# A change to a kernel

A Trainium2 kernel in Tile. Each change is traced through the code before it is run; then its result is given, and at the end why.

## The inputs

From the reference program:

~~~python
D_MODEL = 2048
BATCH = 1
SEQ = 256
DEPTH = 2
N_A_LAYERS = max(DEPTH // 2, 1)
N_B_LAYERS = DEPTH - N_A_LAYERS
SSM_EXPAND = 2
D_INNER = SSM_EXPAND * D_MODEL
SSM_HEAD_DIM = 64
SSM_HEADS = D_INNER // SSM_HEAD_DIM
SSM_GROUPS = 8
D_STATE = 128
D_CONV = 4
CHUNK = 128
GN = SSM_GROUPS * D_STATE
CONV_DIM = D_INNER + 2 * GN
D_IN_PROJ = D_INNER + CONV_DIM + SSM_HEADS
ATT_HEAD_DIM = 64
ATT_HEADS = D_MODEL // ATT_HEAD_DIM
KV_HEADS = 4
Q_PER_KV = ATT_HEADS // KV_HEADS
Q_WIDTH = ATT_HEADS * ATT_HEAD_DIM
KV_WIDTH = KV_HEADS * ATT_HEAD_DIM
WINDOW = 128
ROT_DIM = ATT_HEAD_DIM // 4
ROPE_THETA = 500000.0
ALPHA = (2.0 * DEPTH) ** 0.25
BETA = (8.0 * DEPTH) ** -0.25
EPS = 1e-5
kernel_name = "yoco_mamba2_swa_sink_hybrid"
~~~

The reference program's inputs, by name, type and shape:

~~~text
x: float32 [1, 256, 2048]
positions: int32 [1, 256]
ln_g: float32 [2, 2048]
ln_b: float32 [2, 2048]
a_w_in: float32 [1, 2048, 10304]
a_conv_w: float32 [1, 4, 6144]
a_conv_b: float32 [1, 6144]
a_dt_bias: float32 [1, 64]
a_log: float32 [1, 64]
a_d: float32 [1, 64]
a_norm_w: float32 [1, 4096]
a_w_out: float32 [1, 4096, 2048]
kv_w: float32 [2048, 512]
kv_b: float32 [512]
b_w_in: float32 [1, 2048, 4096]
b_q_bias: float32 [1, 2048]
b_sinks: float32 [1, 32]
b_w_out: float32 [1, 2048, 2048]
~~~

## The kernel

This version passes the check below. Parts that the changes do not touch are left out, as marked.

~~~python
import math
from contextlib import ExitStack
import concourse.bass as bass
import concourse.tile as tile
from concourse import mybir
from concourse._compat import with_exitstack
F32 = mybir.dt.float32
F32R = mybir.dt.float32r
BF16 = mybir.dt.bfloat16
I32 = mybir.dt.int32
U32 = mybir.dt.uint32
AF = mybir.ActivationFunctionType
ALU = mybir.AluOpType
AX = mybir.AxisListType
P = 128
S = 256
D = 2048
KT = D // P
NG = 8
DI = 4096
KT2 = DI // P
NHD = 64
EPS = 1e-5
NR, NH, NL = 6, 4, 4
AHEAD = 2
TD, CB0 = 5, 8
NF = 3
FIRST = [("wr", 1)] * 4 + [("yz", 1)] + [("e", 2)] * 2 + [("xr", 5)] + [("rb", 1)] * 2
def _order():
    steps = {0: (0, 1), 2: (1, 3), 14: (3, 16)}
    o = []
    for k in range(KT):
        if k in steps:
            o.append((0, *steps[k]))
        o += [(i + 1, k, k + 1) for i in range(NF)]
    return o
FILL = [26, 12]
SPLIT = 17
AGAIN = 5
FW = 256 + NF * 128 + 64
XK_AT = [15, 16, 17, 18]
ZPRI = 200
PRE = 1
CPRI = 0
OUT_AT = [[], [6, 7, 8, 9]] + [[4, 6, 8, 9]] * 5 + [[7]]
BLOCKS = list(range(10))
BLOCKS0 = [6, 7, 8, 0, 1, 2, 3, 4, 5, 9]
CB_AT, TR_AT, Y_AT, NSM = 4, 7, 9, 7
NPT = 6
B_ORDER = [("q", 0), ("g", 0), ("q", 1), ("g", 1), ("o", 0), ("q", 2), ("g", 2), ("o", 1),
           ("q", 3), ("g", 3), ("o", 2), ("o", 3)]
RES_AT = [1, 2, 3, 4, 9, 10, 11, 12]
ALPHA = (2.0 * 2) ** 0.25
NEG = -1.0e30
TWO_PI = 2.0 * math.pi
CW1 = 6.28125
CW2 = 0.00193500518798828125
CW3 = TWO_PI - CW1 - CW2
ROUND = 12582912.0
QUANT = 1536.0
PC_CONV = 0
PC_D = PC_CONV + 48 * 5
PC_NW = PC_D + 32
PC_DTB = PC_NW + 32
PC_ALOG = PC_DTB + 1
PC_END = PC_ALOG + 1
@with_exitstack
def trunk(ctx: ExitStack, tc: tile.TileContext, A: dict, out: bass.AP, dbg=None):
    nc = tc.nc
    PSUM = bass.MemoryType.PSUM
    def pool(name, bufs=1, side=None, space=None, stack=ctx):
        kw = {"space": space} if space is not None else {}
        return stack.enter_context(
            tc.tile_pool(name=name, bufs=bufs, side=side, reuse_waits="tile", **kw)
        )
    cst = pool("cst")
    wp = pool("wp")
    mm_ps = pool("mm_ps", space=PSUM)
    ax_ps = pool("ax_ps", space=PSUM)
    dram = pool("dram", space=bass.MemoryType.DRAM)
    uid = [0]
    def nm(s):
        uid[0] += 1
        return f"{s}_{uid[0]}"
    def mm_tile():
        return mm_ps.tile([P, 512], F32, tag="mm", name=nm("mm"), bufs=4)
    def ax_tile():
        return ax_ps.tile([P, 512], F32, tag="ax", name=nm("ax"), bufs=4)
    cc = cst.tile([P, 896], F32, tag="cc", name="cc")
    ident = cc[:, 0:128]
    ones = cc[:, 128:256]
    mask_ssd = cc[:, 256:640]
    tri, anti = cc[:, 256:384], cc[:, 640:768]
    mask_a0 = cc[:, 768:896]
    pc = cst.tile([P, PC_END], F32, tag="pc", name="pc")
    eps_t = cst.tile([P, 1], F32, tag="eps", name="eps_t")
    nc.gpsimd.memset(eps_t[:], EPS)
    class Unit:
        __slots__ = ("h", "l", "parts")
        def tile(self, part, k):
            for a, k0, k1 in self.parts[part]:
                if k0 <= k < k1:
                    return a[:, (k - k0) * P : (k - k0 + 1) * P]
    WHOLE = [(0, 0, KT)]
    BROKEN = [[(0, 0, 1), (144, 1, KT)], [(1968, 0, 1), (16, 1, KT)]]
    BROKEN2 = [[(0, 0, 2), (272, 2, KT)], [(1840, 0, 2), (16, 2, KT)]]
    def new_unit(places):
        u = Unit()
        u.parts = []
        for tag, n, pl in (("wh", NH, places[0]), ("wl", NL, places[1])):
            t = wp.tile([P, 2112], F32R, tag=tag, name=nm(tag), bufs=n)
            u.parts.append([(t[:, o : o + (k1 - k0) * P], k0, k1) for o, k0, k1 in pl])
        u.h, u.l = u.parts[0][0][0], u.parts[1][0][0]
        return u
    def load_half(u, src, c, n=1):
        raw = wp.tile([P, 1024], F32, tag="wr", name=nm("wr"), bufs=NR)
        w = 1024 // n
        for i in range(n):
            nc.sync.dma_start(raw[:, i * w : (i + 1) * w], src[:, c * 1024 + i * w : c * 1024 + (i + 1) * w])
        return raw
    def split_half(u, raw, c, pin=False, pin_h=False):
        for (h, k0, k1), (l, _, _) in zip(*u.parts):
            a, b = max(k0, 8 * c), min(k1, 8 * c + 8)
            if a < b:
                sl = slice((a - k0) * P, (b - k0) * P)
                v = raw[:, (a - 8 * c) * P : (b - 8 * c) * P]
                m = nc.scalar.activation(h[:, sl], v, AF.Copy)
                if pin_h:
                    tc.keep_in_program_order(m)
                m = nc.vector.tensor_tensor(l[:, sl], v, h[:, sl].bitcast(F32), ALU.subtract)
                if pin:
                    tc.keep_in_program_order(m)
    def load_unit(src, places, pin=False, pin_h=False, n=(1, 1)):
        u = new_unit(places)
        raws = [load_half(u, src, c, n[c]) for c in range(2)]
        for c in range(2):
            split_half(u, raws[c], c, pin, pin_h)
        return u
    def load_first():
        us = [new_unit([WHOLE, WHOLE]) for _ in range(NF)]
        raws = []
        for tag, n in FIRST:
            if tag == "xr":
                buf = xr_t
            elif tag == "wr":
                buf = wp.tile([P, 1024], F32, tag="wr", name=nm("first"), bufs=NR)
            else:
                w, bufs = {"rb": (1024, 2), "e": (1536, 2), "yz": (1024, 1)}[tag]
                buf = ap.tile([P, w], F32, tag=tag, name=nm("first"), bufs=bufs)
            raws += [buf[:, i * FW : i * FW + FW] for i in range(n)]
        for k, raw in enumerate(raws):
            nc.sync.dma_start(raw, A["first"][:, k, :])
            parts = [(xH(k, k + 1)[:, 0, :], xL(k, k + 1)[:, 0, :], raw[:, :S])]
            for i, u in enumerate(us):
                ks = slice(k * P, k * P + P)
                parts.append((u.h[:, ks], u.l[:, ks], raw[:, S + i * P : S + i * P + P]))
            for dh, dl, v in parts:
                nc.scalar.activation(dh, v, AF.Copy)
                nc.vector.tensor_tensor(dl, v, dh.bitcast(F32), ALU.subtract)
        return us, raws
    srcs = []
    def wo_srcs(name, j):
        return [A[name][j * 4 + i] for i in range(4)]
    for g in range(NG):
        for b in range(10):
            srcs.append(A["wa"][g * 10 + b])
            if g > 0 and b in OUT_AT[g]:
                srcs.append(A["wo"][(g - 1) * 4 + OUT_AT[g].index(b)])
        if g > 0:
            srcs += [A["wo"][(g - 1) * 4 + i] for i in range(len(OUT_AT[g]), 4)]
    srcs += wo_srcs("wo", NG - 1) + [A["wkv"][i] for i in range(4)]
    places = {}
    for what, j in B_ORDER:
        if what == "g":
            places.update({len(srcs) + i: BROKEN2 if (i, j) == (1, 0) else BROKEN for i in range(4)})
        srcs += wo_srcs({"q": "wq", "g": "wg", "o": "wb"}[what], j)
    units = []
    used = [0]
    def load_next(n, pin=False, pin_h=True):
        for _ in range(n):
            if len(units) == 4:
                nc.sync.dma_start(cc[:], A["cc"])
            for i in [i for i, n in enumerate(XK_AT) if n == len(units)]:
                v = xr[:, i % 2, i // 2 * 1024 : i // 2 * 1024 + 1024]
# ... lines 185 to 194 left out
    def next_unit(behind=False):
        load_next(min(used[0] + 1 + AHEAD, len(srcs)) - len(units), behind, not behind)
        used[0] += 1
        return units[used[0] - 1]
    def mac(ps, ah, al, bh, bl, first, last, pin=False):
        for a, b, i in ((ah, bh, 0), (ah, bl, 1), (al, bh, 2)):
            m = nc.tensor.matmul(ps, a, b, start=first and i == 0, stop=last and i == 2)
            if pin:
                tc.keep_in_program_order(m)
    pending = []
    def later(n, fn):
        pending.append([n, fn])
    def tick():
        ready = []
        for it in list(pending):
            it[0] -= 1
            if it[0] <= 0:
                pending.remove(it)
                ready.append(it[1])
        for fn in ready:
            fn()
    def drain():
        while pending:
            tick()
    xp = pool("xp", side="right")
    xr_t = xp.tile([P, 2 * D + 120], F32, tag="xr", name="xr")
# ... lines 221 to 225 left out
    class Split:
        def __init__(self, name, first, at0, at1):
            gap = (at1 - at0) % 256 // 4
            t = ap.tile([P, KT * S + 64 + S], F32R, tag=name, name=name)
            a = at0 // 4
            b = a + first * S + gap
            self.again = t[:, b + (KT - first) * S : b + (KT - first) * S + S]
            self.first = first
            self.parts = [
                t[:, a : a + first * S].rearrange("p (k s) -> p k s", s=S),
                t[:, b : b + (KT - first) * S].rearrange("p (k s) -> p k s", s=S),
            ]
        def __call__(self, k0, k1):
            i = int(k0 >= self.first)
            assert i or k1 <= self.first
            o = self.first * i
            return self.parts[i][:, k0 - o : k1 - o, :]
    xH = Split("xH", 1, 0, 192)
    xL = Split("xL", 1, 64, 192)
    def pinned(m, pin):
        if pin:
            tc.keep_in_program_order(m)
    def out_unit(aH, aL, h, u, nb, first, rms=None, pin=False, c0=0, c1=512, add=None):
        ps = mm_tile()[:, : c1 - c0]
        hs = slice(h * P, (h + 1) * P)
        if add is not None:
            for i in range(2):
                pinned(nc.tensor.matmul(ps, add[0], add[1 + i], start=i == 0, stop=False), pin)
        for k in range(4):
            ks = slice(k * 512 + c0, k * 512 + c1)
            pinned(nc.tensor.matmul(ps, aH[:, k, hs], u.h[:, ks], start=k == 0 and add is None, stop=False), pin)
            pinned(nc.tensor.matmul(ps, aL[:, k, hs], u.h[:, ks], start=False, stop=False), pin)
            pinned(nc.tensor.matmul(ps, aH[:, k, hs], u.l[:, ks], start=False, stop=k == 3), pin)
        v = xr[:, h, nb * 512 + c0 : nb * 512 + c1]
        if add is not None:
# ... lines 261 to 267 left out
    def out_last(aH, aL, behind, add):
        us = []
        for nb in range(4):
            us.append(next_unit())
            out_unit(aH, aL, 0, us[nb], nb, False)
            behind(0, nb)
        for nb in range(4):
            n = 256 if nb == 3 else 512
            for c0 in range(0, 512, n):
                ps = out_unit(aH, aL, 1, us[nb], nb, False, None, True, c0, c0 + n, add if nb == 3 and c0 else None)
                behind(1, nb, c0, c0 + n, ps)
    def narrow(ps, u, k0, k1, pin=False, again=False):
        for k in range(k0, k1):
            ks = slice(k * P, (k + 1) * P)
            h, l = [x.again if again and k == 0 else x(k, k + 1)[:, 0, :] for x in (xH, xL)]
            mac(ps[:, :S], u.h[:, ks], u.l[:, ks], h, l, k == 0, k == KT - 1, pin)
    def first_products():
        zero = ap.tile([P, S], F32, tag="zz", name="zero", bufs=4)
# ... lines 286 to 289 left out
        nc.sync.dma_start(pc[:], A["pc"])
        pss = [mm_tile() for _ in range(NF + 1)]
        ps = ax_tile()
        def fill(n):
            while n > 0:
                m = min(n, 4)
                tc.keep_in_program_order(nc.tensor.matmul(
                    ps[:].rearrange("p (a b) -> p a b", a=4)[:, :m, :], zero, zero.unsqueeze(1).to_broadcast([P, m, P]),
                    start=True, stop=True,
                ))
                n -= m
        fill(FILL[0])
        for what in _order():
            if what is None:
                fill(FILL[1])
                continue
            i, k0, k1 = what
            if i:
                narrow(pss[i], us[i - 1], k0, k1, True)
                continue
            for k in range(k0, k1):
                for h in range(2):
                    tc.keep_in_program_order(
                        nc.tensor.matmul(
                            pss[0][64 * h : 64 * h + 64, :P], raws[k][:, S + NF * P :], raws[k][:, h * P : (h + 1) * P],
                            start=k == 0, stop=k == KT - 1,
                        )
                    )
        return pss
    dtx = ap.tile([P, 2, NHD], F32, tag="dtx", name="dtx")
    rtk = ap.tile([P, 2, 2 * NHD], F32, tag="rtk", name="rtk")
    rscr = dram.tile([P, S], F32, tag="rscr", name="rscr")
    dt_ended = []
    def make_dt(ps):
        f = [ap.tile([P, S], F32, tag="sm", name=nm("f"), bufs=NSM) for _ in range(5)]
        u, e, rec, z, w, q, dt, da = [x[:, i * P : (i + 1) * P] for x in f[:4] for i in range(2)]
        bias = pc[:, PC_DTB : PC_DTB + 1]
        aneg = ap.tile([P, 1], F32, tag="aneg", name="aneg")
# ... lines 328 to 341 left out
        def second():
            ops = nc.vector
            for d in (13.0, 11.0, 9.0, 7.0, 5.0, 3.0):
                tc.keep_in_program_order(ops.scalar_tensor_tensor(q, q, 1.0 / d, w, ALU.add, ALU.mult))
            tc.keep_in_program_order(ops.scalar_tensor_tensor(q, q, 1.0, z, ALU.add, ALU.mult))
            tc.keep_in_program_order(ops.scalar_tensor_tensor(dt, u, 0.0, q, ALU.max, ALU.add))
            return third
        def third():
# ... lines 350 to 362 left out
            tot = ap.tile([P, 2], F32, tag="tot", name="tot")
            c = nc.scalar.copy(tot[64:128, :], sums[0:64, :, P - 1])
            tc.keep_in_program_order(c)
            for k in range(2):
# ... lines 367 to 371 left out
            for h in range(2):
                r, t = slice(64 * h, 64 * h + 64), slice(h * P, (h + 1) * P)
                nc.scalar.dma_start(rscr[0:64, t], sums[r, 0, :])
                nc.scalar.dma_start(rscr[64:128, t], z[r])
            return sums, dt, f[3]
        return first, second
    def turn_dt(sums, dt, q):
        pt = ax_tile()
        for i, v in enumerate((sums[:, 0, :], sums[:, 1, :], dt)):
            nc.tensor.transpose(pt[:, i * P : (i + 1) * P], v, ident)
        nc.scalar.copy(
            rtk[:].rearrange("p c (k h) -> p k c h", k=2),
            pt[:, :256].rearrange("p (k c h) -> p k c h", k=2, c=2),
# ... lines 385 to 393 left out
    def conv_silu(ps, t, dst):
        def w(i):
            c = PC_CONV + t * 5 + i
            return pc[:, c : c + 1]
        a = ap.tile([P, S], F32, tag="cv", name=nm("cv"), bufs=3)
# ... lines 399 to 410 left out
    def scale_x(i):
        v = xr[:, i % 2, i // 2 * 1024 : i // 2 * 1024 + 1024]
        tc.keep_in_program_order(nc.scalar.activation(v, v, AF.Copy, scale=ALPHA))
    def load_decay(g, hf):
        rb = ap.tile([P, 4, S], F32, tag="rb", name=nm("rb"), bufs=2)
# ... lines 416 to 426 left out
    def load_low(g):
        el = ap.tile([P, 4, S], F32, tag="el", name=nm("el"), bufs=1)
        rows = rscr[64 + g * 8 : 64 + g * 8 + 8, :].rearrange("(i r) q -> r i q", r=2)
        for r in range(2):
            m = (nc.gpsimd if g == 1 else nc.sync).dma_start(
                el[64 * r : 64 * r + 64, :, :], rows[r].partition_broadcast(64)
            )
            if g == 0:
                tc.keep_in_program_order(m)
        els[g] = el
    def sum_decay(g, hf, first=0, last=4):
        rb = rbs[g, hf]
        h0 = g * 8 + hf * 4
        if first == 0:
            es[g, hf] = ap.tile([P, 4, 384], F32, tag="e", name=nm("e"), bufs=2)
        e = es[g, hf]
        for h in range(first, last):
            for c, cols in ((0, slice(0, 256)), (1, slice(256, 384))):
                m = nc.scalar.activation(
                    e[:, h, cols], rb[:, h, c * P :], AF.Relu, scale=-1.0, bias=rtk[:, c, h0 + h : h0 + h + 1]
# ... lines 447 to 449 left out
    def exp_decay(g, hf):
        e = es[g, hf]
        exps[g, hf] = nc.scalar.activation(e[:], e[:], AF.Exp, scale=-1.0).ins
# ... lines 453 to 456 left out
    def in_b(g, ps):
        gs[g].bt = ap.tile([P, S], F32, tag="bt", name=nm("bt"), bufs=1)
        conv_silu(ps, g * 6, gs[g].bt[:])
    def in_c(g, ps):
        gs[g].ct = ap.tile([P, S], F32, tag="ct", name=nm("ct"), bufs=1)
        conv_silu(ps, g * 6 + 1, gs[g].ct[:])
    def in_xs(g, i, ps):
        xs = ap.tile([P, S], F32, tag="sm", name=nm("xs"), bufs=NSM)
        conv_silu(ps, g * 6 + 2 + i, xs[:])
        gs[g].__dict__.setdefault("xs", {})[i] = xs
    def in_z(g, i, ps):
        z = ap.tile([P, S], F32, tag="zz", name=nm("z"), bufs=4)
        with tc.high_priority(ZPRI):
            nc.scalar.activation(z[:], ps[:, :S], AF.Tanh, scale=0.5)
            nc.vector.scalar_tensor_tensor(z[:], z[:], 1.0, ps[:, :S], ALU.add, ALU.mult)
        gs[g].__dict__.setdefault("z", {})[i] = z
    def cb(g):
        st = gs[g]
        cbm = ap.tile([P, 384], F32, tag="cbm", name=nm("cbm"), bufs=1)
        ps = ax_tile()
        nc.tensor.matmul(ps[:, :256], st.bt[:, :128], st.ct[:], start=True, stop=True)
        nc.tensor.matmul(ps[:, 256:384], st.bt[:, 128:], st.ct[:, 128:], start=True, stop=True)
        nc.vector.tensor_tensor(cbm[:], ps[:, :384], mask_ssd, ALU.mult)
        st.cbm = cbm
    def by_cb(g, hf):
        e = es[g, hf]
        nc.vector.tensor_tensor(e[:], e[:], gs[g].cbm[:].unsqueeze(1).to_broadcast([P, 4, 384]), ALU.mult)
    def tr(g):
        st = gs[g]
        st.xd = {}
        for k in range(2):
            ps = ax_tile()
            for i in (2 * k, 2 * k + 1):
                for c in range(2):
                    o = (i % 2) * S + c * P
                    nc.tensor.transpose(ps[:, o : o + P], st.xs[i][:, c * P : (c + 1) * P], ident)
            for i in (2 * k, 2 * k + 1):
                o = (i % 2) * S
                xd = ap.tile([P, 2, 2, 64], F32, tag="xd", name=nm("xd"), bufs=4)
                hh = g * 8 + 2 * i
                m = nc.vector.tensor_tensor(
                    xd[:], ps[:, o : o + S].rearrange("p (c h d) -> p c h d", c=2, h=2),
                    dtx[:, :, hh : hh + 2].unsqueeze(3).to_broadcast([P, 2, 2, 64]), ALU.mult,
                )
                pinned(m, g == 0)
                st.xd[i] = xd
    def ymm(g):
        st = gs[g]
        st.yz = ap.tile([P, 4, S], F32, tag="yz", name=nm("yz"), bufs=1)
        for k in range(2):
            ps = ax_tile()
            for i in (2 * k, 2 * k + 1):
                o = (i % 2) * S
                xd = st.xd[i]
                for c in range(2):
                    cols = slice(o + c * P, o + S)
                    for r in range(2):
                        e = es[g, i // 2][:, 2 * (i % 2) + r, :]
                        nc.tensor.matmul(
                            ps[64 * r : 64 * r + 64, cols], xd[:, c, r, :], e[:, 256:] if c else e[:, :256],
                            start=c == 0, stop=c == 1,
                        )
            two = slice(2 * k, 2 * k + 2)
            nc.vector.tensor_tensor(
                st.yz[:, two, :], ps[:].rearrange("p (i q) -> p i q", i=2), els[g][:, two, :], ALU.mult
            )
            for i in (2 * k, 2 * k + 1):
# ... lines 524 to 526 left out
    def gate(g, i):
# ... lines 528 to 530 left out
        q = ap.tile([P, S], F32, tag="sm", name=nm("sq"), bufs=NSM)
# ... lines 532 to 536 left out
        if i == 0:
            st.y = (
                yp.tile([P, 4, S], F32R, tag="yH", name=nm("yH"), bufs=2),
                yp.tile([P, 4, S], F32R, tag="yL", name=nm("yL"), bufs=2),
# ... lines 541 to 547 left out
    def norm(g):
        st = gs[g]
        ps = ax_tile()
        for h in range(2):
            nc.tensor.matmul(
                ps[:, h : h + 1], st.ss[:, h * P : (h + 1) * P], ones[:, 0:1], start=True, stop=True
            )
        r = yp.tile([P, 32], F32, tag="rms", name=nm("r"), bufs=2)
        r, v, w = [r[:, i : i + 2] for i in (0, 8, 16)]
        if g == 0:
            ops = nc.vector
            ops.tensor_scalar(v, ps[:, :2], 1.0 / 2048.0, EPS, ALU.mult, ALU.add)
            pinned(
                ops.tensor_scalar(r.bitcast(I32), v.bitcast(I32), -0.5, float(0x5F3759DF), ALU.mult, ALU.add), True
            )
            for _ in range(3):
                pinned(ops.tensor_tensor(w, r, r, ALU.mult), True)
                pinned(ops.scalar_tensor_tensor(w, w, -0.5, v, ALU.mult, ALU.mult), True)
                m = ops.scalar_tensor_tensor(r, w, 1.5, r, ALU.add, ALU.mult)
                pinned(m, True)
            rooted.append(m.ins)
        else:
# ... lines 570 to 617 left out
    def out_units(g, nbs):
        for nb in nbs:
            u = next_unit()
            for h in range(2):
                out_unit(*gs[g].y, h, u, nb, False, gs[g].rms)
    first_ps = first_products()
    dt_first, dt_second = make_dt(first_ps[0])
    load_next(1, True)
    dt_begun = dt_first()
    load_next(1, True)
    dt_sums = dt_second()
    load_next(1, True)
    dts = dt_sums()
    load_decay(0, 0)
    for c0, c1 in ((PC_CONV, PC_CONV + 240), (PC_NW, PC_NW + 32)):
        nc.vector.tensor_scalar(pc[:, c0:c1], pc[:, c0:c1], 0.5, None, ALU.mult)
    cs = cst.tile([P, 2, 8], F32, tag="cs", name="cs")
    sn = cst.tile([P, 2, 8], F32, tag="sn", name="sn")
    def rotary():
        posi = ap.tile([P, 2], I32, tag="posi", name="posi")
        tc.keep_in_program_order(nc.gpsimd.dma_start(posi[:], A["pos"]))
        inv = ap.tile([P, 8], F32, tag="inv", name="inv")
        tc.keep_in_program_order(nc.gpsimd.dma_start(inv[:], A["inv"]))
        posf = ap.tile([P, 2], F32, tag="posf", name="posf")
        nc.vector.tensor_copy(posf[:], posi[:])
        ang = ap.tile([P, 2, 8], F32, tag="ang", name="ang")
        nn = ap.tile([P, 2, 8], F32, tag="nn", name="nn")
# ... lines 645 to 652 left out
        sh = ap.tile([P, 2, 8], F32, tag="sh", name="sh")
# ... lines 654 to 659 left out
    def copy_first():
        for x in (xH, xL):
            tc.keep_in_program_order(nc.gpsimd.tensor_copy(x.again, x(0, 1)[:, 0, :].bitcast(F32)))
    def at(t, fn, *a):
        plan.setdefault(t, []).append((fn, *a))
    at(NF - 1, copy_first)
    at(38, rotary)
    for i, t in enumerate((13, 14, 17, 18)):
        at(t, scale_x, i)
    for g in range(NG):
        t = 10 * g
        if g == 0:
            at(TD, turn_dt, *dts)
            at(4, load_decay, 0, 1)
            at(8, load_low, 0)
            pos = dict(cb=CB0, y=13)
            between[11] = [(tr, 0)]
            halves = [(5, 6, 7), (7, 8, 9)]
            by = (9, 10)
        elif g == 1:
            at(10, load_decay, 1, 0)
            at(10, load_decay, 1, 1)
            at(15, load_low, 1)
            pos = dict(cb=6, tr=TR_AT, y=Y_AT, norm=10 + CB_AT)
            halves = [(13, 14, 15), (15, 16, 16)]
            by = (16, 17)
        else:
            at(t - 5, load_decay, g, 0)
            at(t - 5, load_decay, g, 1)
            at(t, load_low, g)
            steps = t - 1
            pos = dict(cb=CB_AT, tr=TR_AT, y=Y_AT, norm=10 + CB_AT)
        for hf in range(2):
            if g < 2:
                sa, sb, ex = halves[hf]
                if (g, hf) != (1, 0):
                    at(sa, sum_decay, g, hf, 0, 2)
                at(sb, sum_decay, g, hf, 2, 4)
            else:
                at(steps + hf, sum_decay, g, hf)
                ex = steps + 1 + hf
            at(ex, exp_decay, g, hf)
        if g == 1:
            at(16, norm, 0)
        at(t + pos["cb"], cb, g)
        for hf in range(2):
            at(by[hf] if g < 2 else t + pos["cb"] + hf, by_cb, g, hf)
        if g > 0:
            at(t + pos["tr"], tr, g)
        at(t + pos["y"], ymm, g)
        if g == 0:
            at(t + pos["y"], sum_decay, 1, 0, 0, 2)
        for i in range(4):
            at(t + pos["y"], gate, g, i)
        if g > 0:
            at(t + pos["norm"], norm, g)
    for g in range(NG):
        group(g)
# ... lines 718 to 720 left out
    x1H = x1s.tile([P, KT, S], F32R, tag="x1H", name="x1H")
    x1L = x1s.tile([P, KT, S], F32R, tag="x1L", name="x1L")
    def norm_stats(st, h, nb, c0=0, c1=512, v=None):
        v = xr[:, h, nb * 512 + c0 : nb * 512 + c1] if v is None else v
        return nc.vector.bn_stats(st[:, h, nb + (c0 > 0), :], v)
    def norm_scale(lp, st, h, n=4):
        mv = lp.tile([P, 2], F32, tag="mv", name=nm("mv"), bufs=2)
        nc.vector.bn_aggr(mv[:], st[:, h, :n, :])
        rs = lp.tile([P, 1], F32, tag="rs", name=nm("rs"), bufs=2)
        nc.scalar.activation(rs[:], mv[:, 1:2], AF.Ln, bias=eps_t[:])
        nc.scalar.activation(rs[:], rs[:], AF.Exp, scale=-0.5)
        return mv, rs
# ... lines 733 to 735 left out
    gbc = lp.tile([P, 2, KT], F32, tag="gbc", name="gbc")
    nc.gpsimd.dma_start(gbc[:], A["gbc"])
    st1 = lp.tile([P, 2, 4, 6], F32, tag="st", name="st1")
    def center_scale(h):
        mv, rs = norm_scale(lp, st1, h)
        nmr = lp.tile([P, 1], F32, tag="nmr", name=nm("nmr"), bufs=2)
        nc.vector.tensor_scalar(nmr[:], mv[:, 0:1], rs[:], -1.0, ALU.mult, ALU.mult)
        return mv, rs, nmr
    def center(h, mv, rs, nmr):
        for c in range(4):
            v = xr[:, h, c * 512 : (c + 1) * 512]
            if c % 2:
                nc.scalar.activation(v, v, AF.Identity, scale=rs[:], bias=nmr[:])
            else:
                nc.vector.tensor_scalar(v, v, mv[:, 0:1], rs[:], ALU.subtract, ALU.mult)
    def turn_x1(h, c, tp, tag, bufs):
        ps = ax_tile()
        for k in range(4):
            pinned(
                nc.tensor.transpose(
                    ps[:, k * P : (k + 1) * P], xr[:, h, c * 512 + k * P : c * 512 + (k + 1) * P], ident
                ), True,
            )
        x1 = tp.tile([P, 512], F32, tag=tag, name=nm("x1"), bufs=bufs)[:].rearrange("p (k t) -> p k t", k=4)
        for k in range(4):
# ... lines 761 to 763 left out
            else:
                nc.scalar.activation(x1[:, k, :], v, AF.Identity, scale=g_, bias=b_)
        dst = (slice(None), slice(c * 4, c * 4 + 4), slice(h * P, (h + 1) * P))
        if (h, c) == (0, 0):
            nc.vector.tensor_copy(x1H[dst], x1)
# ... lines 769 to 775 left out
    for h, nb in ((0, 0), (1, 0), (0, 1), (0, 2), (0, 3), (1, 1), (1, 2), (1, 3)):
        if h == 0:
            us[nb] = next_unit()
        out_unit(*yHL, h, us[nb], nb, False, rms, True)
        norm_stats(st1, h, nb)
        if nb == 3:
# ... lines 782 to 789 left out
    snk = bp.tile([P, 64], F32, tag="snk", name="snk")[:, :32]
    nc.gpsimd.dma_start(snk, A["snk"].partition_broadcast(P))
    def bias_row(src):
        t = bp.tile([P, 512], F32, tag="bias", name=nm("bias"), bufs=2)
        nc.gpsimd.dma_start(t[:], src.partition_broadcast(P))
        return t
    def rope(v, h, n):
        c = cs[:, h : h + 1, :].to_broadcast([P, n, 8])
        s = sn[:, h : h + 1, :].to_broadcast([P, n, 8])
        t = bp.tile([P, 4, 8, 8], F32, tag="rt", name=nm("rt"), bufs=1)
        x1, x2 = v[:, :, 0:8], v[:, :, 8:16]
        a, b, d, e = [t[:, i, :n, :] for i in range(4)]
        nc.vector.tensor_tensor(a, x1, c, ALU.mult)
        nc.vector.tensor_tensor(b, x2, s, ALU.mult)
        nc.vector.tensor_tensor(d, x2, c, ALU.mult)
        nc.vector.tensor_tensor(e, x1, s, ALU.mult)
        nc.vector.tensor_tensor(x1, a, b, ALU.subtract)
        nc.vector.tensor_tensor(x2, d, e, ALU.add)
    def x_stat(ps, h, u, ui, pin=False, last=None):
        todo = [(k, i) for k in range(4) for i in range(3) if i != last]
        todo += [(k, last) for k in range(4) if last]
        for k, i in todo:
            kk = ui * 4 + k
            ks = slice(k * 512, (k + 1) * 512)
            hs = slice(h * P, (h + 1) * P)
            m = nc.tensor.matmul(
                ps[:], (x1H, x1L, x1H)[i][:, kk, hs], (u.h, u.h, u.l)[i][:, ks],
                start=(kk, i) == (0, 0), stop=ui == 3 and (k, i) == todo[-1],
            )
            pinned(m, pin)
    kT = bp.tile([P, 4, S], F32, tag="kT", name="kT")
    vt = bp.tile([P, 2, S], F32, tag="vt", name="vt")
    kvb = bias_row(A["kvb"])
    kv_u = []
    for h in range(2):
# ... lines 825 to 831 left out
            if h == 0:
                for c in ((), (), (0, 1, 2, 3), ())[ui]:
                    turn_x1(1, c, bp, "pt", NPT)
        kd = bp.tile([P, 4, 2, 64], F32, tag="qt", name=nm("kd"), bufs=2)
        nc.vector.tensor_tensor(
            kd[:, :, 0, :], ps[:, :256].rearrange("p (j d) -> p j d", j=4),
            kvb[:, :256].rearrange("p (j d) -> p j d", j=4), ALU.add,
        )
        nc.vector.tensor_tensor(vt[:, h, :], ps[:, 256:], kvb[:, 256:], ALU.add)
        rope(kd[:, :, 0, :], h, 4)
        nc.gpsimd.tensor_copy(kd[:, :, 1, :], kd[:, :, 0, :])
        def ktr(h=h, kd=kd):
            pt = ax_tile()
            for j in range(4):
                nc.tensor.transpose(
                    pt[:, j * P : (j + 1) * P], kd[:, j, :, :].rearrange("p a d -> p (a d)"), ident
                )
            nc.scalar.copy(kT[:, :, h * P : (h + 1) * P], pt[:].rearrange("p (j t) -> p j t", j=4))
        later(2, ktr)
    def residual(c, h):
        if h == 0:
            for i, n in enumerate(("lng", "lnb")):
                gb1[i] = bp.tile([P, 512], F32, tag=f"gb{i}", name=nm("gb1"), bufs=1)
                nc.gpsimd.dma_start(gb1[i][:], A[n][0, c * 512 : (c + 1) * 512].partition_broadcast(P))
        v = xr[:, h, c * 512 : (c + 1) * 512]
        tc.keep_in_program_order(nc.vector.tensor_tensor(v, v, gb1[0][:], ALU.mult))
        nc.vector.tensor_tensor(v, v, gb1[1][:], ALU.add)
    gb1 = {}
    for c in range(4):
        for h in range(2):
            later(RES_AT[2 * c + h], lambda c=c, h=h: residual(c, h))
    qT = {}
    sg = {}
    os_ = {}
    def q_block(j):
        pss = [mm_tile(), mm_tile()]
        qb = bias_row(A["qb"][j * 512 : (j + 1) * 512])
        for ui in range(4):
            u = next_unit()
            for h in range(2):
                x_stat(pss[h], h, u, ui)
            tick()
        for h in range(2):
            qt = bp.tile([P, 8, 64], F32, tag="qt", name=nm("qt"), bufs=2)
            qf = qt[:].rearrange("p a d -> p (a d)")
            nc.vector.tensor_tensor(qf, pss[h][:], qb[:], ALU.add)
            rope(qt[:], h, 8)
            def qtr(h=h, qf=qf):
                pt = ax_tile()
                for p_ in range(4):
                    nc.tensor.transpose(
                        pt[:, p_ * P : (p_ + 1) * P], qf[:, p_ * P : (p_ + 1) * P], ident
                    )
                q2 = bp.tile([P, 4, P], F32, tag="qT", name=nm("qT"), bufs=2)
                nc.scalar.activation(
                    q2[:], pt[:].rearrange("p (a t) -> p a t", a=4), AF.Copy, scale=0.125
                )
                qT[j, h] = q2
            later(1, qtr)
    def gate_block(j):
        t = bp.tile([P, 4, S], F32, tag="sg", name=nm("sg"), bufs=2)
        sg[j] = t
        for p_ in range(4):
            u = next_unit()
            ps = mm_tile()
            for k in range(KT):
                mac(ps[:, :S], u.tile(0, k), u.tile(1, k), x1H[:, k, :], x1L[:, k, :], k == 0, k == KT - 1)
            tick()
            nc.scalar.activation(t[:, p_, :], ps[:, :S], AF.Tanh, scale=0.5)
            nc.vector.scalar_tensor_tensor(
                t[:, p_, :], t[:, p_, :], 1.0, ps[:, :S], ALU.add, ALU.mult
            )
    def attend(j, h):
        nk = P * (h + 1)
        q2 = qT[j, h]
        p = bp.tile([P, 8, P], F32, tag=f"p{h}", name=nm("p"), bufs=1)
        per = 512 // nk
        for b in range(0, 4, per):
            pss = [ax_tile(), ax_tile()]
            for i in range(per):
                for par in range(2):
                    rows = slice(64 * par, 64 * par + 64)
                    nc.tensor.matmul(
                        pss[par][:, i * nk : (i + 1) * nk], q2[rows, b + i, :], kT[rows, j, :nk],
                        start=True, stop=True,
                    )
            for par in range(2):
                v = p[:, par * 4 + b : par * 4 + b + per, :]
                if h == 0:
                    nc.vector.tensor_tensor(
                        v, pss[par][:].rearrange("p (a k) -> p a k", a=per),
                        mask_a0.unsqueeze(1).to_broadcast([P, per, P]), ALU.add,
                    )
                    continue
                two = pss[par][:].rearrange("p (a c k) -> p a c k", a=per, c=2)
                nc.scalar.copy(v, two[:, :, 1, :])
                nc.vector.copy_predicated(
                    v, mask_a0.bitcast(U32).unsqueeze(1).to_broadcast([P, per, P]), two[:, :, 0, :]
                )
        sk = snk[:, j * 8 : j * 8 + 8]
        sm = bp.tile([P, 8, 8], F32, tag="sm", name=nm("sm"), bufs=2)
        mx, ng, rs, es, ri = [sm[:, i, :] for i in range(5)]
        nc.vector.tensor_reduce(mx, p[:], AX.X, ALU.max)
        nc.vector.tensor_tensor(mx, mx, sk, ALU.max)
        nc.vector.tensor_scalar(ng, mx, -1.0, None, ALU.mult)
        nc.vector.tensor_tensor(es, sk, ng, ALU.add)
        nc.scalar.activation(es, es, AF.Exp)
        for r in range(8):
            nc.scalar.activation(
                p[:, r, :], p[:, r, :], AF.Exp, bias=ng[:, r : r + 1], accum_out=rs[:, r : r + 1]
            )
        nc.vector.tensor_tensor(rs, rs, es, ALU.add)
        nc.vector.reciprocal(ri, rs)
        nc.vector.tensor_tensor(p[:], p[:], ri.unsqueeze(2).to_broadcast([P, 8, P]), ALU.mult)
        pts = {}
        def turn_p():
            for par in range(2):
                pt = ax_tile() if h else mm_tile()
                for a in range(4):
                    nc.tensor.transpose(pt[:, a * P : (a + 1) * P], p[:, par * 4 + a, :], ident)
                for kc in range(h + 1):
                    t = bp.tile([P, 512], F32, tag="pt", name=nm("pt"), bufs=NPT)
                    if h:
                        nc.vector.tensor_tensor(
                            t[:].rearrange("p (a q) -> p a q", a=4), pt[:].rearrange("p (a q) -> p a q", a=4),
                            (anti, tri)[kc].unsqueeze(1).to_broadcast([P, 4, P]), ALU.mult,
                        )
                    elif par:
                        nc.scalar.copy(t[:], pt[:])
                    else:
                        nc.vector.tensor_copy(t[:], pt[:])
                    pts[kc, par] = t
        def pv():
            ov = ax_tile()
            for kc in range(h + 1):
                for par in range(2):
                    nc.tensor.matmul(
                        ov[64 * par : 64 * par + 64, :], vt[:, kc, j * 64 : j * 64 + 64], pts[kc, par][:],
                        start=kc == 0, stop=kc == h,
                    )
            o = bp.tile([P, 4, P], F32, tag="o", name=nm("o"), bufs=1)
            hs = slice(h * P, (h + 1) * P)
            nc.vector.scalar_tensor_tensor(
                o[:], ov[:].rearrange("p (a t) -> p a t", a=4), 0.5, sg[j][:, :, hs], ALU.mult, ALU.mult
            )
            if j not in os_:
                os_[j] = (
                    bp.tile([P, 4, S], F32R, tag="oH", name=nm("oH"), bufs=2),
                    bp.tile([P, 4, S], F32R, tag="oL", name=nm("oL"), bufs=2),
                )
            oH, oL = os_[j]
            nc.scalar.activation(oH[:, :, hs], o[:], AF.Copy)
            nc.vector.tensor_tensor(oL[:, :, hs], o[:], oH[:, :, hs].bitcast(F32), ALU.subtract)
        last = j == 3
        later(4 if last and h == 0 else 3, turn_p)
        later((5 if last else 6) if h == 0 else (8 if 0 < j < 3 else 4), pv)
        if h == 0:
            later(1 if last else 3, lambda: attend(j, 1))
    for what, j in B_ORDER[:-1]:
        if what == "q":
            q_block(j)
            later(2, lambda j=j: attend(j, 0))
        elif what == "g":
            gate_block(j)
        else:
            for nb in range(4):
                u = next_unit()
                for h in range(2):
                    out_unit(*os_[j], h, u, nb, j == 0)
                tick()
    drain()
    x1_stack.close()
    gp = pool("gp", side="right")
    gb2 = [gp.tile([P, D], F32, tag=f"gb{i}", name=f"gb2_{i}") for i in range(2)]
    nc.gpsimd.dma_start(gb2[0][:], A["lng"][1].partition_broadcast(P))
    nc.gpsimd.dma_start(gb2[1][:], A["lnb"][1].partition_broadcast(P))
    st2 = bp.tile([P, 2, 5, 6], F32, tag="st", name="st2")
    ordered = tc.keep_in_program_order
    sc, ts = {}, {}
    def cols(nb, c0=0, c1=512):
        return slice(nb * 512 + c0, nb * 512 + c1)
    def store(h, sl, eng=nc.sync):
        ordered(eng.dma_start(out[h * P : (h + 1) * P, sl], xr[:, h, sl]))
    def centre(h, nb):
        t = bp.tile([P, 512], F32, tag="pt", name=nm("t"), bufs=NPT)
        ordered(nc.vector.scalar_tensor_tensor(
            t[:], xr[:, h, cols(nb)], sc[h][0][:, 0:1], gb2[0][:, cols(nb)], ALU.subtract, ALU.mult
        ))
        ts[h, nb] = t
    def scale(h, nb, c0=0, c1=512):
        sl = cols(nb, c0, c1)
        ordered(nc.vector.scalar_tensor_tensor(
            xr[:, h, sl], ts[h, nb][:, c0:c1], sc[h][1][:], gb2[1][:, sl], ALU.mult, ALU.add
        ))
        store(h, sl)
    def norm_aside(h, nb, nmr):
        v = xr[:, h, cols(nb)]
        ordered(nc.scalar.activation(v, v, AF.Identity, scale=sc[h][1][:], bias=nmr[:]))
        ordered(nc.gpsimd.tensor_tensor(v, v, gb2[0][:, cols(nb)], ALU.mult))
        ordered(nc.gpsimd.tensor_tensor(v, v, gb2[1][:, cols(nb)], ALU.add))
        store(h, cols(nb))
    def last(end):
        pieces = [(1, 0, 256), (1, 256, 512), (2, 0, 512)]
        pss = [ax_tile()[:, : p[2] - p[1]] for p in pieces]
        for p, ps in zip(pieces, pss):
            ordered(nc.tensor.matmul(ps, ident, gb2[1][:, cols(*p)], start=True, stop=False))
        sc[1] = norm_scale(bp, st2, 1, 5)
        dg = bp.tile([P, P], F32, tag="dg", name="dg")
        ordered(nc.scalar.activation(dg[:], ident, AF.Copy, scale=sc[1][1][:]))
        ordered(nc.scalar.copy(xr[:, 1, cols(3, 256)], end))
        for c in (1, 2):
            centre(1, c)
            for p, ps in zip(pieces, pss):
                if p[0] == c:
                    ordered(nc.tensor.matmul(ps, dg[:], ts[1, c][:, p[1] : p[2]], start=False, stop=True))
                    ordered(nc.scalar.copy(xr[:, 1, cols(*p)], ps))
                    store(1, cols(*p), nc.sync if p == pieces[0] else nc.scalar)
        centre(1, 0)
        scale(1, 0)
        centre(1, 3)
        scale(1, 3, 0, 256)
        scale(1, 3, 256)
    def behind(h, nb, c0=0, c1=512, v=None):
        ordered(norm_stats(st2, h, nb, c0, c1, v))
        if (h, nb) == (0, 3):
            sc[0] = norm_scale(bp, st2, 0, 4)
            centre(0, 0)
            nmr = bp.tile([P, 1], F32, tag="nmr", name="nmr")
            ordered(nc.vector.tensor_scalar(nmr[:], sc[0][0][:, 0:1], sc[0][1][:], -1.0, ALU.mult, ALU.mult))
            scale(0, 0)
            for c in range(1, 4):
                norm_aside(0, c, nmr)
        elif (h, c0 + c1) == (1, 768):
            last(v)
    if PRE:
        tc.keep_in_program_order(nc.scalar.preload_act_table_set("natural_log_exp_and_others"))
    rr = gp.tile([P, P + 512], F32R, tag="rr", name="rr")
    one, rH, rL = rr[:, :P], rr[:, P : P + 256], rr[:, P + 256 :]
    v = xr[:, 1, cols(3, 256)]
    nc.scalar.activation(one, ident, AF.Copy)
    nc.scalar.activation(rH, v, AF.Copy)
    nc.vector.tensor_tensor(rL, v, rH.bitcast(F32), ALU.subtract)
    out_last(*os_[3], behind, (one, rH, rL))
def _layout(inputs):
    import numpy as np
    f = {k: np.asarray(v) for k, v in inputs.items()}
    c = np.ascontiguousarray
    a = {}
    x = f["x"][0]
    a["xt"] = c(x.T.reshape(KT, P, S).transpose(1, 0, 2))
    a["xk"] = c(x.reshape(2, P, D).transpose(1, 0, 2))
    def wstat(w):
        k, n = w.shape
        return c(w.reshape(k // P, P, n // P, P).transpose(2, 1, 0, 3).reshape(n // P, P, k))
    def xstat(w, per, n):
        k, m = w.shape
        return c(
            w.reshape(k // (per * P), per, P, m // n, n).transpose(3, 0, 2, 1, 4).reshape(-1, P, per * n)
        )
    w = f["a_w_in"][0]
    o_xs, o_b, o_c, o_dt = DI, 2 * DI, 2 * DI + 1024, 2 * DI + 2048
    order = []
    for g in range(NG):
        blk = [o_b + g * P, o_c + g * P]
        blk += [o_xs + g * 512 + i * P for i in range(4)]
        blk += [g * 512 + i * P for i in range(4)]
        order += [blk[k] for k in (BLOCKS0 if g == 0 else BLOCKS)]
    cols = np.concatenate([np.arange(s, s + P) for s in order])
    a["wa"] = wstat(w[:, cols])
    wdt = w[:, o_dt:].reshape(KT, P, NHD).transpose(1, 0, 2)
    a["first"] = np.concatenate([a.pop("xt")] + [a["wa"][i].reshape(P, KT, P) for i in range(NF)] + [wdt], 2)
    conv = np.concatenate([f["a_conv_w"][0], f["a_conv_b"]], 0)
    corder = []
    for g in range(NG):
        corder += [o_b - DI + g * P, o_c - DI + g * P] + [g * 512 + i * P for i in range(4)]
    cv = np.stack([conv[:, s : s + P] for s in corder], 0).transpose(2, 0, 1).reshape(P, 240)
    dsk = np.repeat(f["a_d"][0], 64).reshape(32, P).T
    nw = f["a_norm_w"][0].reshape(32, P).T
    two = lambda v: np.concatenate([v, v])[:, None]
    a["pc"] = c(np.concatenate([cv, dsk, nw, two(f["a_dt_bias"][0]), two(f["a_log"][0])], 1))
    wo = f["a_w_out"][0]
    a["wo"] = xstat(wo, 4, 512).reshape(4, NG, P, 2048).transpose(1, 0, 2, 3).reshape(32, P, 2048)
    a["lng"], a["lnb"] = f["ln_g"], f["ln_b"]
    a["gbc"] = c(np.stack([f[k][0].reshape(KT, P).T for k in ("ln_g", "ln_b")], 1))
    a["wkv"] = xstat(f["kv_w"], 4, 512)
    a["kvb"] = f["kv_b"]
    wi = f["b_w_in"][0]
    a["wq"] = xstat(wi[:, :D], 4, 512)
    a["wg"] = wstat(wi[:, D:])
    a["qb"] = f["b_q_bias"][0]
    a["snk"] = f["b_sinks"][0].reshape(4, 4, 2).transpose(0, 2, 1).reshape(32)
    wb = f["b_w_out"][0]
    a["wb"] = xstat(wb, 4, 512).reshape(4, 4, P, 2048).transpose(1, 0, 2, 3).reshape(16, P, 2048)
    a["pos"] = c(f["positions"][0].reshape(2, P).T)
    inv = (np.float64(500000.0) ** (-np.arange(0, 16, 2) / 16.0)).astype(np.float32)
    a["inv"] = np.tile(inv[None], (P, 1))
    i = np.arange(P)
    cc = np.zeros((P, 896), np.float32)
    cc[:, 0:128] = np.eye(P)
    cc[:, 128:256] = 1.0
    tri = (i[None, :] >= i[:, None]).astype(np.float32)
    cc[:, 256:384] = tri
    cc[:, 384:512] = 1.0
    cc[:, 512:640] = tri
    cc[:, 640:768] = 1.0 - tri
    cc[:, 768:896] = np.where(i[None, :] <= i[:, None], 0.0, NEG)
    a["cc"] = cc
    return {k: c(v) for k, v in a.items()}
def kernel(**inputs):
    import concourse.bacc as _bacc
    import concourse.tile as _tile
    from concourse import mybir as _mybir
    from concourse.bass_utils import run_bass_kernel_spmd as _run
    nc = _bacc.Bacc("TRN2", target_bir_lowering=False, num_devices=1, dynamic_dma_scratch_size=8192)
    arrays, args = {}, {}
    for name, a in _layout(inputs).items():
        arrays[f"in_{name}"] = a
        args[name] = nc.dram_tensor(
            f"in_{name}", a.shape, _mybir.dt.from_np(a.dtype), kind="ExternalInput"
        ).ap()
    out = nc.dram_tensor("out_0", (S, D), _mybir.dt.float32, kind="ExternalOutput").ap()
    with _tile.TileContext(nc) as tc:
        trunk(tc, args, out)
    r = _run(nc, [arrays], core_ids=[0])
    return r.results[0]["out_0"].reshape(1, S, D)
~~~

## The check

Each version is built for the chip and then run in the instruction-level simulator with its race detector on. The run must end, and the outputs must be finite and agree with the reference within bounds. A version can fail by a data race, a semaphore race, a deadlock, NaN or inf, wrong values, a read of memory that it has not written, or a refusal by the build. The simulator fills memory that was never written with NaN and refuses most reads of bytes that still belong to an earlier tile. Tile gives a tile its slot at its first write; tiles of one tag take their slots in the order in which the code first writes them, while other ready work may be reordered; a deadlock over slots is found when the kernel is built.

## Change 1, to the kernel above

~~~diff
--- before.py
+++ after.py
@@ -86,12 +86,13 @@
         return mm_ps.tile([P, 512], F32, tag="mm", name=nm("mm"), bufs=4)
     def ax_tile():
         return ax_ps.tile([P, 512], F32, tag="ax", name=nm("ax"), bufs=4)
-    cc = cst.tile([P, 896], F32, tag="cc", name="cc")
+    cc = cst.tile([P, 1024], F32, tag="cc", name="cc")
     ident = cc[:, 0:128]
     ones = cc[:, 128:256]
     mask_ssd = cc[:, 256:640]
     tri, anti = cc[:, 256:384], cc[:, 640:768]
     mask_a0 = cc[:, 768:896]
+    mask_own = cc[:, 896:960]
     pc = cst.tile([P, PC_END], F32, tag="pc", name="pc")
     eps_t = cst.tile([P, 1], F32, tag="eps", name="eps_t")
     nc.gpsimd.memset(eps_t[:], EPS)
@@ -909,12 +910,20 @@
         for b in range(0, 4, per):
             pss = [ax_tile(), ax_tile()]
             for i in range(per):
-                for par in range(2):
-                    rows = slice(64 * par, 64 * par + 64)
-                    nc.tensor.matmul(
-                        pss[par][:, i * nk : (i + 1) * nk], q2[rows, b + i, :], kT[rows, j, :nk],
-                        start=True, stop=True,
-                    )
+                for part in range(h + 1):
+                    for par in range(2):
+                        rows = slice(64 * par, 64 * par + 64)
+                        if h == 0:
+                            nc.tensor.matmul(
+                                pss[par][:, i * nk : (i + 1) * nk], q2[rows, b + i, :], kT[rows, j, :nk],
+                                start=True, stop=True,
+                            )
+                            continue
+                        qs, at = slice(64 * part, 64 * part + 64), i * nk + 64 * (1 - part)
+                        nc.tensor.matmul(
+                            pss[par][qs, at : at + 192], q2[rows, b + i, qs],
+                            kT[rows, j, 64 * part : 64 * part + 192], start=True, stop=True,
+                        )
             for par in range(2):
                 v = p[:, par * 4 + b : par * 4 + b + per, :]
                 if h == 0:
@@ -923,11 +932,14 @@
                         mask_a0.unsqueeze(1).to_broadcast([P, per, P]), ALU.add,
                     )
                     continue
-                two = pss[par][:].rearrange("p (a c k) -> p a c k", a=per, c=2)
-                nc.scalar.copy(v, two[:, :, 1, :])
-                nc.vector.copy_predicated(
-                    v, mask_a0.bitcast(U32).unsqueeze(1).to_broadcast([P, per, P]), two[:, :, 0, :]
-                )
+                got = pss[par][:].rearrange("p (a k) -> p a k", a=per)
+                nc.scalar.copy(v, got[:, :, 64:192])
+                for part, m, at in ((0, mask_own, 192), (1, mask_a0[:, 64:], 0)):
+                    qs = slice(64 * part, 64 * part + 64)
+                    nc.vector.copy_predicated(
+                        v[qs, :, qs], m[qs].bitcast(U32).unsqueeze(1).to_broadcast([64, per, 64]),
+                        got[qs, :, at : at + 64],
+                    )
         sk = snk[:, j * 8 : j * 8 + 8]
         sm = bp.tile([P, 8, 8], F32, tag="sm", name=nm("sm"), bufs=2)
         mx, ng, rs, es, ri = [sm[:, i, :] for i in range(5)]
@@ -1126,7 +1138,7 @@
     inv = (np.float64(500000.0) ** (-np.arange(0, 16, 2) / 16.0)).astype(np.float32)
     a["inv"] = np.tile(inv[None], (P, 1))
     i = np.arange(P)
-    cc = np.zeros((P, 896), np.float32)
+    cc = np.zeros((P, 1024), np.float32)
     cc[:, 0:128] = np.eye(P)
     cc[:, 128:256] = 1.0
     tri = (i[None, :] >= i[:, None]).astype(np.float32)
@@ -1134,6 +1146,7 @@
     cc[:, 384:512] = 1.0
     cc[:, 512:640] = tri
     cc[:, 640:768] = 1.0 - tri
+    cc[:, 896:1024] = np.tril(np.ones((P, P)))
     cc[:, 768:896] = np.where(i[None, :] <= i[:, None], 0.0, NEG)
     a["cc"] = cc
     return {k: c(v) for k, v in a.items()}
~~~

### Trace

1. The diff, hunk by hunk.
- Hunk 1: `cc` grows from 896 to 1024 fp32 columns in pool `cst`; new name `mask_own = cc[:, 896:960]`.
- Hunk 2: in `attend`, h == 0 keeps its matmul; h == 1 issues, per `i`, `part` and `par`, a matmul with 64 queries (`q2[rows, b + i, qs]`), 192 keys, into `pss[par][qs, at : at + 192]` (tag `ax`, 4 bufs).
- Hunk 3: the evacuation for h == 1 becomes a ScalarE copy of `got[:, :, 64:192]` and two VectorE `copy_predicated` calls on 64 partitions each.
- Hunks 4 and 5: the host array `cc` grows to 1024 columns, with `np.tril` in 896:1024.

2. Who writes `mask_own`? `nc.sync.dma_start(cc[:], A["cc"])` copies the whole tile, and both sides are now [128, 1024]. The bytes exist before any `attend`. Growth is 128 × 4 = 512 bytes per partition; the total cannot be formed, since several pools are declared in lines left out. The hand-padded tiles (2112, `2 * D + 120`) affect placement.

3. The name `at` is assigned in `attend`. It becomes a local there, and the outer `at(t, fn, *a)` is not called inside `attend` or its closures `turn_p` and `pv`. For h == 0 the local is never read, because both paths reach `continue` first. No clash.

4. h == 0: `range(h + 1)` gives one `part`, and the matmul is the old one with nk = 128, per = 4. The instruction stream is unchanged.

5. h == 1 matmuls by hand: nk = 256, per = 2, b = 0, 2.
- i = 0, part 0: partitions 0:64, at = 64, columns 64:256, keys 0:192.
- i = 0, part 1: partitions 64:128, at = 0, columns 0:192, keys 64:256.
- i = 1, part 0: at = 320, columns 320:512.
- i = 1, part 1: at = 256, columns 256:448.
The last column is 512, the end of the bank; the key slice ends at 256 = S. Relative to each block of 256, partitions 0:64 hold key c − 64 at column c for c in 64:256, and partitions 64:128 hold key c + 64 at column c for c in 0:192.

6. Is the matmul legal? `lhsT` and `rhs` both start at partition 64·par, K = 64; M = 64 with output start 0 or 64. The Trainium skill, "TensorE: Matmul & The Clock Gate", says the row position follows the operands' start partition and the column position the output's start, at 0/32/64/96. All four positions (0,0), (64,0), (0,64), (64,64) meet that. The row tile is set by `par`, and each `par` has its own tile `pss[par]`, so the two row tiles of one pair `pss` do not write one bank. The two `part` values in one bank are different column tiles on disjoint partitions.

7. Written-bits: every matmul has `start=True, stop=True`, so nothing accumulates. The i = 1 matmul clears bits over the bank on its quadrants but leaves the data of i = 0, which is later only read.

8. Does any read touch PSUM that these matmuls leave unwritten? Unwritten per block: partitions 0:64 columns 0:64, and partitions 64:128 columns 192:256.
- `nc.scalar.copy(v, got[:, :, 64:192])`: partitions 0:64 are written over 64:256, partitions 64:128 over 0:192; 64:192 lies in both.
- part 0 reads `got[0:64, :, 192:256]`, inside 64:256.
- part 1 reads `got[64:128, :, 0:64]`, inside 0:192.
The two holes are exactly the regions no read names.

9. What the passing code put in `p`: for query row r and column c, current-chunk key 128 + c where c ≤ r, and previous-chunk key c where c > r, because `mask_a0` is nonzero (NEG) for c > r. `turn_p` then relies on that layout through `(anti, tri)[kc]`.

10. New values, rows r in 0:64. The copy sets `v[r, c] = got[r, 64 + c]` = key c for c in 0:128, the previous chunk. For c ≥ 64, c > r holds, so key c is wanted. For c in 0:64, `copy_predicated` writes `got[r, 192 + c]` = key 128 + c where `mask_own[r, c]` is nonzero. `np.tril` gives 1 where c ≤ r, and the bits of 1.0 are nonzero as U32. Check r = 0: column 0 takes key 128, columns 1 to 127 keep keys 1 to 127. Check r = 63: columns 0 to 63 take keys 128 to 191, columns 64 to 127 keep keys 64 to 127. Both match step 9.

11. New values, rows r in 64:128. The copy sets `v[r, c] = got[r, 64 + c]` = key 128 + c. For c < 64, c ≤ r holds, so the current chunk is wanted. For c = 64 + c', `m = mask_a0[:, 64:]`, so `m[r, c']` is nonzero where 64 + c' > r, and the source `got[r, c']` is key 64 + c' = c. Check r = 64: column 64 keeps key 192, columns 65 to 127 take keys 65 to 127. Check r = 127: no column is replaced, keys 128 to 255. The layout agrees with step 9 again.

12. Operand legality of `copy_predicated`. Shapes: `v[qs, :, qs]` is [64, 2, 64], the mask broadcast [64, 2, 64], the source [64, 2, 64]. One tensor input comes from PSUM. The Trainium skill, "VectorE: DVE Perf Modes", says the back end refuses a `CopyPredicated` whose SBUF inputs start on different partitions. `m[qs]` slices partitions with the same `qs` as `v` and `got`, so all start at 0 for part 0 and at 64 for part 1. `m[qs]` with a single slice selects dim 0, the partitions. The `bitcast(U32)` keeps a 4-byte element.

13. Ordering. The ScalarE copy and the VectorE reads share bank `pss[par]`, and VectorE overwrites parts of `v` that ScalarE wrote. Both are tile accesses that Tile tracks: the write-after-write on `p` puts each `copy_predicated` behind the copy, which also separates the two engines on the bank. The neighbours on VectorE are the second `copy_predicated`, on disjoint partitions, and `tensor_reduce(mx, p[:], ...)`, which reads `p` and depends on all of them. The removed block held no explicit wait or pin.

14. Slots. Tag `ax` still takes two tiles per b, first written in the order par 0, par 1, and both are released after their readers. No tile is added, and the first writes and the readers of the tiles keep their places in the order, so no new cycle over slots arises.

15. Weighing. No fault follows from the printed lines. Each needed score is computed from the same operands as before and lands in the same place in `p`. The riskiest new access is the PSUM read beside the unwritten corners, closed by `at = i * nk + 64 * (1 - part)` with the offsets 192 and 0 in `((0, mask_own, 192), (1, mask_a0[:, 64:], 0))`. The remaining doubt is the 512 extra bytes of SBUF, which cannot be summed. The version is expected to pass.

Verdict before the run: it passes the check (chance of passing: 88 in 100).

### Result

The version passed the check. It also gave the right result on a Trainium2 chip.

## Why change 1 passed

A near version read memory that it had not written, or went out of bounds:

~~~text
RuntimeError: Attempt to read data for psum tensor ax_1049_8508 (id: 222) accessed memory that's potentially conflicting with
  - ax_1012_8218 (line 88, id: 211)
~~~

From that version to this one:

~~~diff
--- before.py
+++ after.py
@@ -87,5 +87,5 @@
     def ax_tile():
         return ax_ps.tile([P, 512], F32, tag="ax", name=nm("ax"), bufs=4)
-    cc = cst.tile([P, 896], F32, tag="cc", name="cc")
+    cc = cst.tile([P, 1024], F32, tag="cc", name="cc")
     ident = cc[:, 0:128]
     ones = cc[:, 128:256]
@@ -93,4 +93,5 @@
     tri, anti = cc[:, 256:384], cc[:, 640:768]
     mask_a0 = cc[:, 768:896]
+    mask_own = cc[:, 896:960]
     pc = cst.tile([P, PC_END], F32, tag="pc", name="pc")
     eps_t = cst.tile([P, 1], F32, tag="eps", name="eps_t")
@@ -919,7 +920,7 @@
                             )
                             continue
-                        qs = slice(64 * part, 64 * part + 64)
+                        qs, at = slice(64 * part, 64 * part + 64), i * nk + 64 * (1 - part)
                         nc.tensor.matmul(
-                            pss[par][qs, i * nk + 64 * part : i * nk + 64 * part + 192], q2[rows, b + i, qs],
+                            pss[par][qs, at : at + 192], q2[rows, b + i, qs],
                             kT[rows, j, 64 * part : 64 * part + 192], start=True, stop=True,
                         )
@@ -932,9 +933,12 @@
                     )
                     continue
-                two = pss[par][:].rearrange("p (a c k) -> p a c k", a=per, c=2)
-                nc.scalar.copy(v, two[:, :, 1, :])
-                nc.vector.copy_predicated(
-                    v, mask_a0.bitcast(U32).unsqueeze(1).to_broadcast([P, per, P]), two[:, :, 0, :]
-                )
+                got = pss[par][:].rearrange("p (a k) -> p a k", a=per)
+                nc.scalar.copy(v, got[:, :, 64:192])
+                for part, m, at in ((0, mask_own, 192), (1, mask_a0[:, 64:], 0)):
+                    qs = slice(64 * part, 64 * part + 64)
+                    nc.vector.copy_predicated(
+                        v[qs, :, qs], m[qs].bitcast(U32).unsqueeze(1).to_broadcast([64, per, 64]),
+                        got[qs, :, at : at + 64],
+                    )
         sk = snk[:, j * 8 : j * 8 + 8]
         sm = bp.tile([P, 8, 8], F32, tag="sm", name=nm("sm"), bufs=2)
@@ -1135,5 +1139,5 @@
     a["inv"] = np.tile(inv[None], (P, 1))
     i = np.arange(P)
-    cc = np.zeros((P, 896), np.float32)
+    cc = np.zeros((P, 1024), np.float32)
     cc[:, 0:128] = np.eye(P)
     cc[:, 128:256] = 1.0
@@ -1143,4 +1147,5 @@
     cc[:, 512:640] = tri
     cc[:, 640:768] = 1.0 - tri
+    cc[:, 896:1024] = np.tril(np.ones((P, P)))
     cc[:, 768:896] = np.where(i[None, :] <= i[:, None], 0.0, NEG)
     a["cc"] = cc
~~~

For h == 1 each score matmul writes only 192 of the 256 columns of its block, on 64 partitions. Every `pss[par]` tile therefore has holes that still hold an earlier `ax` tile's bytes. The rule comes from the check: the simulator refuses most reads of bytes that still belong to an earlier tile.

The near version wrote at `i * nk + 64 * part`. Per block, partitions 0:64 got columns 0:192 and partitions 64:128 got columns 64:256. It kept `nc.scalar.copy(v, two[:, :, 1, :])`, which reads columns 128:256 on all 128 partitions, so it reached the hole at partitions 0:64, columns 192:256. Its `copy_predicated` source `two[:, :, 0, :]` covered the other hole, partitions 64:128, columns 0:64. The message names two `ax` tiles, `ax_1049_8508` and `ax_1012_8218`, and no instruction; the ScalarE copy is likely the refused read. In the original kernel those two reads were safe because one matmul wrote all `nk` columns on all partitions.

Here `at = i * nk + 64 * (1 - part)` makes partitions 0:64 hold columns 64:256 and partitions 64:128 hold 0:192. The full-height read `got[:, :, 64:192]` lies in both ranges, and `got[qs, :, at : at + 64]` with 192 and 0 stays on the half that wrote it. The chip run gave the right result as well.

The trace in hindsight. The forecast was right. Step 8 decided it: it set the three reads against the ranges written in step 5 and found that the two holes, partitions 0:64 columns 0:64 and partitions 64:128 columns 192:256, are read by no instruction. Steps 10 and 11 closed the values.

Step 2 rested on left-out lines for the pool total; the build accepting the kernel settles the 512 extra bytes per partition. Step 12 assumed that `m[qs]` with one slice selects partitions; the right result on the chip settles that, along with the four tile positions of step 6.

To carry over. When a matmul is narrowed to write only part of a PSUM tile taken from a rotating tag, list the written range per partition half and column, and check every later read of that tile against it. This includes the source of a `copy_predicated` whose mask would discard the value.
